# A change to a kernel

A Trainium2 kernel in raw Bass. Each change is traced through the code before it is run; then its result is given, and at the end why.

## The inputs

From the reference program:

~~~python
D_MODEL = 1024
BATCH = 1
SEQ = 1024
DEPTH = 1
DEC_BATCH = 1
DEC_SEQ = 64
PAST_LEN = 512
CHUNK = 64
Q_BLOCK = 128
H_FOX = 8
HD_FOX = 64
D_FOX = H_FOX * HD_FOX
D_CONV = 512
CONV_WIDTH = 31
CONV_STATE = CONV_WIDTH - 1
H_MEM = 4
HD_MEM = 128
D_MEM = H_MEM * HD_MEM
N_MEM = 256
N_BRANCH = 3
PEER_HEADS = 8
PEER_NKEYS = 128
PEER_N = PEER_NKEYS * PEER_NKEYS
PEER_DK = 256
PEER_TOPK = 16
PEER_TOK_BLOCK = 128
EPS = 1e-6
OFF_Q = 0
OFF_K = OFF_Q + D_FOX
OFF_V = OFF_K + D_FOX
OFF_F = OFF_V + D_FOX
OFF_GLU = OFF_F + H_FOX
OFF_MQ = OFF_GLU + 2 * D_CONV
OFF_G = OFF_MQ + D_MEM
IN_COLS = OFF_G + N_BRANCH * D_MODEL
kernel_name = 'fox_conformer_memory_peer_stream_step'
_drawn_inputs = setup_inputs
def setup_inputs(seed: int = 0) -> dict:
    key = jax.random.key(seed)
    ks = iter(jax.random.split(key, 40))
    def nrm(shape, scale):
        return jax.random.normal(next(ks), shape, jnp.float32) * scale
    def gain(shape):
        return 1.0 + nrm(shape, 0.05)
    L = DEPTH
    return {
        'x_prompt': nrm((BATCH, SEQ, D_MODEL), 1.0),
        'x_sample': nrm((DEC_BATCH, DEC_SEQ, D_MODEL), 1.0),
        'mem_prompt': nrm((BATCH, N_MEM, D_MODEL), 1.0),
        'cache_fox_k': nrm((L, DEC_BATCH, PAST_LEN, H_FOX, HD_FOX), 1.0),
        'cache_fox_v': nrm((L, DEC_BATCH, PAST_LEN, H_FOX, HD_FOX), 1.0),
        'cache_fox_logf': jax.nn.log_sigmoid(2.5 + nrm((L, DEC_BATCH, PAST_LEN, H_FOX), 0.5)),
        'cache_conv': nrm((L, DEC_BATCH, CONV_STATE, D_CONV), 0.5),
        'cache_mem_k': nrm((L, DEC_BATCH, N_MEM, H_MEM, HD_MEM), 1.0),
        'cache_mem_v': nrm((L, DEC_BATCH, N_MEM, H_MEM, HD_MEM), 1.0),
        'norm1_w': gain((L, D_MODEL)),
        'w_in': nrm((L, D_MODEL, IN_COLS), D_MODEL ** -0.5),
        'b_forget': 2.5 + nrm((L, H_FOX), 0.5),
        'fox_q_norm': gain((L, HD_FOX)),
        'fox_k_norm': gain((L, HD_FOX)),
        'w_fox_o': nrm((L, D_FOX, D_MODEL), D_FOX ** -0.5),
        'w_dw': nrm((L, CONV_WIDTH, D_CONV), CONV_WIDTH ** -0.5),
        'b_dw': nrm((L, D_CONV), 0.02),
        'conv_ln_w': gain((L, D_CONV)),
        'conv_ln_b': nrm((L, D_CONV), 0.02),
        'w_conv_o': nrm((L, D_CONV, D_MODEL), D_CONV ** -0.5),
        'mem_norm_w': gain((L, D_MODEL)),
        'w_mem_kv': nrm((L, D_MODEL, 2 * D_MEM), D_MODEL ** -0.5),
        'mem_q_norm': gain((L, HD_MEM)),
        'mem_k_norm': gain((L, HD_MEM)),
        'w_mem_o': nrm((L, D_MEM, D_MODEL), D_MEM ** -0.5),
        'w_out': nrm((L, D_MODEL, D_MODEL), D_MODEL ** -0.5),
        'norm2_w': gain((L, D_MODEL)),
        'peer_w_q': nrm((L, D_MODEL, PEER_HEADS * PEER_DK), D_MODEL ** -0.5),
        'peer_keys1': nrm((L, PEER_HEADS, PEER_NKEYS, PEER_DK // 2), (PEER_DK // 2) ** -0.5),
        'peer_keys2': nrm((L, PEER_HEADS, PEER_NKEYS, PEER_DK // 2), (PEER_DK // 2) ** -0.5),
        'peer_u': nrm((L, PEER_N, D_MODEL), D_MODEL ** -0.5),
        'peer_v': nrm((L, PEER_N, D_MODEL), 0.3),
    }
def setup_inputs(seed=0):
    import zlib
    import numpy as np
    out = dict(_drawn_inputs(seed))
    spreads = {}
    factors = {'cache_fox_logf': 21.532,
     'fox_q_norm': 4.113,
     'b_dw': 2.803,
     'conv_ln_b': 4.258,
     'mem_q_norm': 7.335}
    for name, (base, spread) in spreads.items():
        noise = np.random.default_rng([zlib.crc32(name.encode()), seed]).standard_normal(out[name].shape)
        drawn = base * np.exp(spread * noise) if base else spread * noise
        out[name] = __import__('jax').numpy.asarray(drawn.astype(out[name].dtype))
    for name, factor in factors.items():
        out[name] = (out[name] * factor).astype(out[name].dtype)
    return out
~~~

## The kernel

This version passes the check below. Parts that the changes do not touch are left out, as marked.

~~~python
from contextlib import ExitStack
import concourse.bass as bass
from concourse import mybir
F32 = mybir.dt.float32
F32R = mybir.dt.float32r
U32 = mybir.dt.uint32
ALU = mybir.AluOpType
ACT = mybir.ActivationFunctionType
AX = mybir.AxisListType.X
P = 128
D = 1024
KC = D // P
SEQ = 1024
NT = SEQ // P
SAM = 64
SAMPLE = NT
PAST = 512
TOK = SEQ + P
HF, DF = 8, 64
HM, DM = 4, 128
NMEM = 256
# ... lines 22 to 25 left out
NH, NK, TOPK = 8, 128, 16
# ... lines 27 to 33 left out
S0 = 1
BANK = 512
CONV_OUT = SEQ + HIST + SAM
class Chain:
    def __init__(self, eng, sem):
        self.eng, self.sem, self.n = eng, sem, 0
        self.taken = 0
    def step(self, ins):
# ... lines 42 to 50 left out
class Phase:
    def __init__(self, nc, tag, side=None):
        self.nc, self.tag, self.side, self.started = nc, tag, side, []
        self.stack = ExitStack()
    def __enter__(self):
        self.stack.enter_context(self.nc.cleanup_on_exit())
        return self
    def __exit__(self, *a):
        return self.stack.__exit__(*a)
    def sb(self, name, shape, dt=F32):
        return self.stack.enter_context(self.nc.sbuf_tensor(f"{self.tag}_{name}", shape, dt, side=self.side))
    def banks(self, name, n):
        return self.stack.enter_context(self.nc.psum_tensor(f"{self.tag}_{name}_ps", [P, n, BANK], F32))
    def sem(self, name, start=S0):
        sem = self.nc.alloc_semaphore(name=f"{self.tag}_{name}")
        if start:
            self.started.append(sem)
        return sem
    def start(self):
        engines = (self.nc.sync, self.nc.gpsimd, self.nc.scalar, self.nc.tensor, self.nc.vector)
        for k, sem in enumerate(self.started):
            engines[k % len(engines)].sem_inc(sem, S0)
# ... lines 73 to 78 stand in the diff
IN_CHUNKS = ("g0", "mk", "g1", "mv", "ga", "gb", "g2", "g3", "g4", "v", "g5", "q", "k", "mq")
NORMS = {"mk": DM, "q": DF, "k": DF, "mq": DM}
TURN_LAG = 2
Y_STORES = (("g3", 4), ("g4", 4), ("v", 5), ("g5", 6))
CACHED_RING = 3
class Group:
    def __init__(self, chunk, at, j=0):
        self.chunk, self.at, self.j = chunk, at, j
        self.kind = ("norm" if chunk in NORMS else "copy" if chunk in ("v", "mv") else chunk if chunk in ("ga", "gb", "f") else "gate")
        self.rows = P if chunk in ("mk", "mv") else TILE_ROWS[at] if self.kind in ("norm", "copy", "gate") else P
def front_groups():
# ... lines 90 to 93 left out
        elif name in ("ga", "gb"):
# ... lines 95 to 99 left out
    for i, g in enumerate(groups):
        g.i = i
        before = groups[:i]
        g.norm = sum(o.kind == "norm" for o in before)
        g.by_act = sum(o.kind in ("copy", "gate") for o in before)
# ... lines 105 to 111 stand in the diff
    last = {name: max(g.i for g in groups if g.chunk == name) for name in IN_CHUNKS + ("f",)}
    column = {"q": 0, "k": HF * DF, "v": 2 * HF * DF, "ga": C_GLU, "gb": C_GLU + DC, "mq": C_MQ}
    column.update({f"g{n}": C_G + n * BANK for n in range(GATES // BANK)})
    ROW_RING = 3
# ... lines 116 to 122 stand in the diff
        with nc.sbuf_tensor("front_mem_T_upper", [P, KC, NMEM], F32R) as mh, nc.sbuf_tensor("front_mem_T_lower", [P, KC, NMEM], F32R) as ml:
            pass
        aT = p.sb("conv_input_T", [P, CT, 2 * HIST + SEQ + SAM])
        taps = p.sb("conv_taps", [P, CT, CW])
        kept = p.sb("kept_rows", [P, ROW_RING, BANK])
        rows = p.sb("norm_rows", [P, ROW_RING, BANK])
        glu = p.sb("glu_gate", [P, 2, BANK])
        squares = p.sb("squares", [P, BANK])
        sums = p.sb("head_sums", [P, 2, BANK // DF])
# ... lines 132 to 134 left out
        bias = p.sb("forget_bias", [HF, 1])
# ... lines 136 to 145 left out
        past_T, suffix, ones = (kept[0:HF, k, :] for k in range(ROW_RING))
# ... lines 147 to 154 left out
        s_raw, s_wh, s_wl = p.sems("w_in_sbuf", KC), p.sem("w_upper"), p.sem("w_lower")
        s_group = p.sem("group_done")
        s_kept, s_kout = p.sem("rows_kept"), p.sems("rows_stored", ROW_RING)
        s_sq, s_ss, s_rs, s_ri, s_scaled, s_norm = (p.sem(n) for n in ("squares", "sums", "roots", "scales", "scaled", "normed"))
        s_nout = p.sems("normed_stored", ROW_RING)
        s_turn, s_turnk, s_tout = p.sem("turned"), p.sem("turned_kept"), p.sems("turned_stored", 2)
        s_a = p.sem("conv_input")
# ... lines 162 to 167 stand in the diff
        mem_x = io["mem_prompt"][0].rearrange("(t p) d -> t p d", p=P)
        x_p = io["x_prompt"][0].rearrange("(t p) d -> t p d", p=P)
        by_rows = lambda name: io[name].rearrange("l b (t p) h d -> (l b t) p (h d)", p=P)
# ... lines 171 to 174 left out
        def rows_of(xi):
            return TILE_ROWS[xi] if xi <= NT else P
# ... lines 177 to 185 left out
        turn_index = {g.i: (g.norm if g.chunk == "mk" else CACHED + g.norm) for g in norm_groups}
        p.start()
        with nc.Block() as block:
            @block.sync
            def _(sp):
# ... lines 191 to 193 left out
                def load_w(ci):
                    name = IN_CHUNKS[ci]
                    if ci:
                        sp.wait_ge(s_wl, S0 + KC * ci)
# ... lines 198 to 215 left out
                sp.dma_start(bias[:], io["b_forget"][0].rearrange("(h o) -> h o", o=1)).then_inc(s_bias, 16)
                sp.dma_start(fw[:], io["w_in"][0, :, 3 * HF * DF:C_GLU].rearrange("(k p) n -> p k n", p=P)).then_inc(s_fw, 16)
# ... lines 218 to 236 left out
                def store_turned(ti, dst, n, halves):
                    sp.wait_ge(s_turnk, S0 + ti + 1)
                    if halves:
                        for k in range(2):
                            sp.dma_start(dst[k::2].rearrange("h d t -> d h t"), stage[k * DF:(k + 1) * DF, ti % 2, :, 0:n]).then_inc(s_tout[ti % 2], 16)
                    else:
                        for k in range(2):
                            sp.dma_start(dst[2 * k:2 * k + 2].rearrange("h d t -> d h t"), stage[:, ti % 2, 2 * k:2 * k + 2, 0:n]).then_inc(s_tout[ti % 2], 16)
# ... lines 245 to 256 left out
                def store_past():
                    sp.wait_ge(s_pkey, S0 + 1)
                    sp.dma_start(scr["kT"][:, DF, SEQ:SEQ + PAST], past_T).then_inc(s_decout, 16)
                    for at in range(0, SEQ + PAST + SAM, BANK):
                        n = min(BANK, SEQ + PAST + SAM - at)
                        sp.dma_start(scr["kT"][:, DF + 1, at:at + n], ones[:, 0:n]).then_inc(s_decout, 16)
                    for at, n in SPANS:
                        sp.dma_start(scr["qT"][:, DF, at:at + n], ones[:, 0:n]).then_inc(s_decout, 16)
                def store_decay():
                    sp.wait_ge(s_krow, S0 + 1)
                    sp.dma_start(scr["kT"][:, DF, 0:SEQ], key_row[:, 0:SEQ]).then_inc(s_decout, 16)
                    sp.dma_start(scr["kT"][:, DF, SEQ + PAST:SEQ + PAST + SAM], key_row[:, SEQ:]).then_inc(s_decout, 16)
                    sp.dma_start(scr["qT"][:, DF + 1, 0:SEQ + SAM], run).then_inc(s_decout, 16)
# ... lines 270 to 275 stand in the diff
                        load_w(ci + 1)
                    if g.i == first["gb"]:
                        store_past()
                    store(g)
                    if (g.chunk, g.at) in Y_STORES:
                        j = Y_STORES.index((g.chunk, g.at))
                        sp.wait_ge(s_y, S0 + j + 1)
                        sp.dma_start(scr["y"][j], y[:, j % 2, :]).then_inc(s_yout[j % 2], 16)
# ... lines 284 to 290 left out
                    if 0 <= i < PAST // P:
                        store_turned(MEMS + i, scr["kT"][:, 0:DF, SEQ + i * P:SEQ + (i + 1) * P], P, True)
                    elif PAST // P <= i < CACHED:
                        j = i - PAST // P
                        store_turned(MEMS + i, scr["mkT"][1, :, :, j * P:(j + 1) * P], P, False)
                    if 0 <= i < CACHED - CACHED_RING:
# ... lines 297 to 302 stand in the diff
                sp.wait_ge(s_endout, S0 + 32)
                for b in range(2):
                    sp.wait_ge(s_yout[b], S0 + 16 * CT // 2)
                for b in range(ROW_RING):
                    sp.wait_ge(s_nout[b], S0 + 16 * stored(b, len(norm_groups)))
# ... lines 308 to 313 stand in the diff
                pool.memset(c.causal[:], 0.0).then_inc(s_zero, 1)
                pool.wait_ge(s_zero, S0 + 2)
                pool.affine_select(out=c.ident[:], in_=c.ident[:], compare_op=ALU.not_equal, fill=1.0, base=0,
                                   pattern=[[-1, P]], channel_multiplier=1).then_inc(s_ident, 1)
                pool.affine_select(out=c.causal[:], in_=c.causal[:], compare_op=ALU.is_ge, fill=MASKED, base=0,
                                   pattern=[[-1, P]], channel_multiplier=1).then_inc(s_ident, 1)
                for ci in range(len(IN_CHUNKS)):
                    b = ci % 2
                    if ci >= 2:
                        pool.wait_ge(s_group, S0 + last[IN_CHUNKS[ci - 2]] + 1)
                    for k in range(KC):
                        pool.wait_ge(s_raw[k], S0 + 16 * (ci + 1))
                        pool.tensor_copy(wh[b][:, k, :], raw[:, k, :]).then_inc(s_wh, 1)
                        pool.wait_ge(s_wh, S0 + KC * ci + k + 1)
                        pool.tensor_tensor(wl[b][:, k, :], raw[:, k, :], wh[b][:, k, :].bitcast(F32), ALU.subtract).then_inc(s_wl, 1)
# ... lines 329 to 334 left out
            def _(pe):
                pe.wait_ge(s_ident, S0 + 1)
                pe.wait_ge(s_vec, S0 + 16 * 5)
                pe.transpose(pC[:, 1, 0:V_ROWS], rows[0:V_ROWS, 0, 0:P], c.ident[0:V_ROWS, 0:V_ROWS]).then_inc(s_cturn, 1)
# ... lines 339 to 346 left out
                def bank_free(i):
# ... lines 348 to 350 left out
                    if o.kind == "norm":
                        pe.wait_ge(s_scaled, S0 + o.norm + 1)
# ... lines 353 to 356 left out
                def group(g):
                    ci = IN_CHUNKS.index(g.chunk) if g.kind != "f" else 0
                    b, bank = ci % 2, g.i % NB
# ... lines 360 to 364 left out
                    for k in range(KC):
                        if g.i == first[g.chunk] and g.kind != "f":
                            pe.wait_ge(s_wl, S0 + KC * ci + k + 1)
# ... lines 368 to 438 left out
            def _(act):
# ... lines 440 to 446 left out
                def upper(xi):
# ... lines 448 to 454 left out
                    for k in range(KC):
                        ins = act.activation(turned_x(xi, "upper")[:, k, :], pT[:, 2 * (xi % 2) + k // 4, k % 4 * P:k % 4 * P + n], ACT.Copy,
                                             scale=c.vec[:, v0 + k:v0 + k + 1])
# ... lines 458 to 460 left out
                def take(g):
                    bank = g.i % NB
                    act.wait_ge(s_group, S0 + g.i + 1)
                    if g.kind == "norm":
# ... lines 465 to 469 left out
                        act.activation(sums[0:g.rows, m % 2, 0:heads], sums[0:g.rows, m % 2, 0:heads], ACT.Sqrt, scale=1.0 / NORMS[g.chunk],
                                       bias=c.eps[0:g.rows, 0:1]).then_inc(s_rs, 1)
# ... lines 472 to 483 left out
                    elif g.kind == "gb":
                        _, n = SPANS[g.at]
# ... lines 486 to 519 left out
            def _(dve):
# ... lines 521 to 529 left out
                def lower(xi):
# ... lines 531 to 533 left out
                    for k in range(KC):
                        ins = dve.scalar_tensor_tensor(turned_x(xi, "lower")[:, k, :], pT[:, 2 * (xi % 2) + k // 4, k % 4 * P:k % 4 * P + n],
# ... lines 536 to 539 left out
                def take(g):
                    if g.kind == "norm":
                        m, bank, head = g.norm, g.i % NB, NORMS[g.chunk]
# ... lines 543 to 596 left out
                def logf_rows():
# ... lines 598 to 600 left out
                    dve.tensor_copy(logf[0:SAM, NT, :], pT[0:SAM, 3, NT * HF:(NT + 1) * HF]).then_inc(s_lrows, 1)
# ... lines 602 to 606 left out
                def conv():
                    t = Chain(dve, s_tap)
                    dve.wait_ge(s_a, S0 + len(SPANS) * CT)
                    dve.wait_ge(s_decout, S0 + 16 * 13)
                    for j in range(CT):
# ... lines 612 to 615 left out
                        for k in range(1, CW):
                            ins = dve.scalar_tensor_tensor(yj, a[:, k:k + CONV_OUT], taps[:, j, k:k + 1], yj, ALU.mult, ALU.add)
# ... lines 618 to 638 left out
                dve.wait_ge(s_group, S0 + last["mv"] + 1)
# ... lines 640 to 653 left out
FOX_UNITS, MEM_UNITS = HF * (NT + 1), HM * (NT + 1)
UNITS = FOX_UNITS + MEM_UNITS
PROBS = 3
COLUMNS = 8
FOX_AHEAD, MEM_AHEAD = 2, 4
class Unit:
    def __init__(self, n):
        self.n, self.head, self.tile = n, n // (NT + 1), n % (NT + 1)
        self.fox = n < FOX_UNITS
        self.h = self.head if self.fox else self.head - HF
        self.b = self.head % 2
        self.rows = TILE_ROWS[self.tile]
        self.q_at = self.tile * P
        sample = self.tile == SAMPLE
        if self.fox:
            self.k_at, self.keys = (SEQ, PAST + SAM) if sample else (0, (self.tile + 1) * P)
            self.blocks = [(NT + j, P) for j in range(PAST // P)] + [(NT + PAST // P, SAM)] if sample else [(j, P) for j in range(self.tile + 1)]
        else:
            self.k_at, self.keys = NMEM * sample, NMEM
            self.blocks = [(NMEM // P * sample + j, P) for j in range(NMEM // P)]
        self.part = 2 if sample else self.tile // 4
        self.span = 3 * self.head + self.part
        self.col = 0 if sample else self.tile % 4 * P
        self.groups = [self.blocks[i:i + 4] for i in range(0, len(self.blocks), 4)]
        self.first, self.last = self.tile in (0, 4, SAMPLE), self.tile in (3, 7, SAMPLE)
class Span:
    def __init__(self, units):
        u = units[-1]
        self.n, self.fox, self.h, self.b, self.head, self.part = u.span, u.fox, u.h, u.b, u.head, u.part
        self.at, self.cols = units[0].q_at, sum(v.rows for v in units)
        self.blocks = [(vt, keys, units[j - 4 * self.part].col if self.fox and self.part < 2 and j > 4 * self.part else 0)
                       for j, (vt, keys) in enumerate(u.blocks)]
        self.groups = sum(len(v.groups) for v in units)
def attention_plan():
    units = [Unit(n) for n in range(UNITS)]
    step = -FOX_AHEAD
    for u in units:
        step = max(step, u.n - (FOX_AHEAD if u.fox else MEM_AHEAD))
        u.step, u.col_at = step, u.n % COLUMNS
        u.banks = [2 * (u.n % 2), 2 * (u.n % 2) + 1] if u.fox else [u.n % 4]
        u.slot, u.at = (u.n % PROBS, 0) if u.fox else (u.n // 2 % PROBS, u.n % 2 * BANK)
        before = units[:u.n]
# ... lines 696 to 705 left out
def blocks_at(n, spans):
    head, tile = n // (NT + 1), n % (NT + 1)
    now = []
    if 4 <= tile < SAMPLE and head < HF + HM:
        s = spans[3 * head]
        now.append((s, [b for b in range(len(s.blocks)) if b * 4 // len(s.blocks) == tile - 4]))
    for h, place in ((head, tile - SAMPLE), (head - 1, tile + 1)):
        if 0 <= h < HF + HM and 0 <= place < 4:
            s = spans[3 * h + 1]
            now.append((s, [b for b in range(len(s.blocks)) if b * 4 // len(s.blocks) == place]))
    if tile == 3 and head:
        s = spans[3 * head - 1]
# ... lines 718 to 734 stand in the diff
    END = UNITS + 4
# ... lines 736 to 749 stand in the diff
        with nc.Block() as block:
            @block.sync
            def _(sp):
# ... lines 753 to 755 left out
                m_p = io["mem_v_prompt"][0, 0].rearrange("(t p) h d -> h p t d", p=P)
                m_c = io["cache_mem_v"][0, 0].rearrange("(t p) h d -> h p t d", p=P)
                def load(head):
# ... lines 759 to 765 stand in the diff
                        h = head - HF
                        sp.dma_start(qT[b][:], scr["mqT"][h, :, 0:SEQ + SAM]).then_inc(s_in[b], 16)
                        sp.dma_start(kT[b][:, 0:NMEM], scr["mkT"][0, h]).then_inc(s_in[b], 16)
                        sp.dma_start(kT[b][:, NMEM:2 * NMEM], scr["mkT"][1, h]).then_inc(s_in[b], 16)
                    if head >= 2:
                        sp.wait_ge(s_sums, S0 + 3 * (head - 1))
                    if head < HF:
                        sp.wait_ge(s_ones, S0 + 2)
                        cols = slice(b * DF, (b + 1) * DF)
                        sp.dma_start(v[b][:, 0:NT, cols], v_p[head]).then_inc(s_v[b], 16)
                        sp.dma_start(v[b][:, NT:NT + n_past, cols], v_c[head]).then_inc(s_v[b], 16)
                        sp.dma_start(v[b][0:SAM, NT + n_past, cols], v_s[head]).then_inc(s_v[b], 16)
# ... lines 778 to 785 left out
            def rows_of(u):
                return probs[u.slot][0:u.rows, u.at:u.at + u.keys]
            def scores_of(u):
                return S[0:u.rows, u.banks[0]:u.banks[-1] + 1, :].rearrange("p a n -> p (a n)")[:, 0:u.keys]
            @block.gpsimd
            def _(pool):
                pool.memset(v[0][:, :, DF:], 1.0).then_inc(s_ones, 1)
# ... lines 793 to 800 stand in the diff
                    K = DF + 2 if u.fox else DM
                    loads = lambda head: 16 * sum(2 if o < HF else 3 for o in range(head % 2, head + 1, 2))
                    if u.tile == 0:
                        pe.wait_ge(s_in[u.b], S0 + loads(u.head))
# ... lines 805 to 824 stand in the diff
                            at = (vt - u.blocks[0][0]) * P
                            ins = pe.transpose(T[0:keys, g % 2, k * P:k * P + u.rows], probs[u.slot][0:u.rows, u.at + at:u.at + at + keys],
                                               c.ident[0:u.rows, 0:u.rows])
                        ins.then_inc(s_turn, 1)
                def sums(s, some):
                    if 0 in some:
                        for e in range(2):
                            pe.wait_ge(s_kept[e], S0 + kept(s.until, e))
                        pe.wait_ge(s_o, S0 + max(0, s.n - 1))
                        if s.part == 0:
                            pe.wait_ge(s_v[s.b], S0 + 16 * sum(3 if o < HF else 2 for o in range(s.b, s.head + 1, 2)))
                    for i in some:
                        vt, keys, at = s.blocks[i]
                        ins = pe.matmul(O[:, s.n % 2, at:s.cols], v[s.b][0:keys, vt, :], pT[s.part][0:keys, i, at:s.cols],
                                        start=(i == 0), stop=(i == len(s.blocks) - 1), skip_group_check=True)
                        if i == len(s.blocks) - 1:
                            ins.then_inc(s_sums, 1)
# ... lines 842 to 849 left out
            def keep(eng, copy, u, e):
                for k, (g, blocks) in enumerate(zip(u.group, u.groups)):
                    if g % 2 == e:
                        keys = blocks[0][1]
                        eng.wait_ge(s_turn, S0 + g + 1)
                        eng.wait_ge(s_sums, S0 + max(0, u.span - 2))
                        copy(pT[u.part][0:keys, 4 * k:4 * k + len(blocks), u.col:u.col + u.rows],
                             T[0:keys, e, :].rearrange("p (k t) -> p k t", t=P)[:, 0:len(blocks), 0:u.rows]).then_inc(s_kept[e], 1)
            @block.scalar
            def _(act):
                def exps(u):
                    k = u.col_at
# ... lines 862 to 876 stand in the diff
            @block.vector
            def _(dve):
                def maxes(u):
# ... lines 880 to 913 stand in the diff
U_RING, V_RING = 8, 8
GROUP = 4
COLS = 32
# ... lines 917 to 933 left out
class Weights:
    def __init__(self, phase, name, source):
        self.source, self.pieces = source, source.shape[0] // P
        self.buf = phase.sb(name, [P, self.pieces, source.shape[1]])
        self.ready = phase.sem(f"{name}_in_sbuf")
    def load(self, sp):
        for k in range(self.pieces):
# ... lines 941 to 957 stand in the diff
        self.keysT = sb("keys_T", [P, 2 * NH, NK])
        self.stats, self.mv, self.std, self.rstd = sb("ln_stats", [P, 6]), sb("ln_mean_var", [P, 2]), sb("ln_std", [P, 1]), sb("ln_scale", [P, 1])
        self.ss, self.root, self.inv = sb("x2_sum", [P, 1]), sb("x2_root", [P, 1]), sb("x2_scale", [P, 1])
        self.idx, self.g = sb("expert_idx", [P, HEADS_AHEAD, TOPK], U32), sb("expert_gate", [P, HEADS_AHEAD, TOPK])
        self.twins = sb("twin_identity", [P, SAM])
        self.twin_idx, self.twin_g = sb("twin_idx", [P, HEADS_AHEAD, TOPK // 2], U32), sb("twin_gate", [P, HEADS_AHEAD, TOPK // 2])
        self.dots, self.gl, self.wt = (sb(n, [P, COLS]) for n in ("dots", "gelu", "weights"))
        self.qs, self.qT = sb("q", [P, 2 * NK]), sb("q_T", [P, 2, P])
        self.top, self.topi, self.topf = sb("side_top", [P, 2, TOPK]), sb("side_idx", [P, 2, TOPK], U32), sb("side_idx_f", [P, 2, TOPK])
        self.hot = sb("one_hot", [P, 2 * TOPK * TOPK])
        self.best, self.pos = sb("best", [P, TOPK]), sb("best_pos", [P, TOPK], U32)
        self.split, self.splitf = sb("pos_split", [P, 2, TOPK], U32), sb("pos_split_f", [P, 2, TOPK])
        self.pick, self.iota = sb("picked", [P, 2 * TOPK]), sb("iota", [P, TOPK])
        self.ebias, self.ex, self.esum, self.einv = sb("exp_bias", [P, 1]), sb("exps", [P, TOPK]), sb("exp_sum", [P, 1]), sb("exp_scale", [P, 1])
        with Lent(nc, None) as lent:
            self.foxT, self.memT = lent.sb("fox_T", [P, DC // P, SEQ + SAM]), lent.sb("mem_T", [P, HM, SEQ + SAM])
            lent.sem = p.sem
            self.w_branch = {n: Weights(lent, f"w_{n}_o", io[f"w_{n}_o"][0]) for n in ("fox", "mem", "conv")}
        self.u = [sb(f"u_rows{k}", [P, D]) for k in range(U_RING)]
        self.v = [sb(f"v_rows{k}", [P, D]) for k in range(V_RING)]
        self.x2.append(sb("x2_1", [P, D]))
# ... lines 979 to 985 stand in the diff
        self.w_q = [Weights(p, "w_q_low", io["peer_w_q"][0][:, 0:half])]
        with Lent(nc, "right") as lent:
            self.y, self.m = ([lent.sb(f"{n}{b}", shape) for b in range(2)] for n, shape in (("merge_y", [P, CT, P]), ("merged", [P, D])))
            self.gates = [lent.sb(f"gates{k}", [P, D]) for k in range(2)]
            self.yn, self.convT = lent.sb("y_normed", [P, DC]), lent.sb("conv_T", [P, CT, P])
            self.mT0, self.gain0 = lent.sb("merged_T_0", [P, KC, P]), lent.sb("norm2_gain_0", [P, D])
        self.w_q.append(Weights(p, "w_q_high", io["peer_w_q"][0][:, half:2 * half]))
def merge_and_experts(nc, io, scr, c, L, p):
    h2, h2T, x2, mT, gain, keysT = L.h2, L.h2T, L.x2, L.mT, L.gain, L.keysT
    ss, root, inv, idx, g, twins, twin_idx, twin_g = L.ss, L.root, L.inv, L.idx, L.g, L.twins, L.twin_idx, L.twin_g
    dots, gl, wt, diag, qs, qT, u, v = L.dots, L.gl, L.wt, L.diag, L.qs, L.qT, L.u, L.v
    top, topi, topf, hot = L.top, L.topi, L.topf, L.hot
# ... lines 998 to 1017 left out
    s_sq, s_root, s_inv = p.sem("x2_squares"), p.sem("x2_root"), p.sem("x2_scale")
# ... lines 1019 to 1025 left out
    with nc.Block() as block:
        @block.sync
        def _(sp):
            def load_y(t):
                n, at = TILE_ROWS[t], SEQ + HIST if t == SAMPLE else t * P
                sp.wait_ge(s_yturn, S0 + max(0, t - 1))
                sp.dma_start(y[t % 2][:, :, 0:n], scr["y"].rearrange("j p t -> p j t")[:, :, at:at + n]).then_inc(s_yin[t % 2], 16)
# ... lines 1033 to 1038 left out
            def load_x(t):
                halves = [io["x_sample"][0]] * 2 if t == SAMPLE else [x_p[t, 0:SAM, :], x_p[t, SAM:P, :]]
                for k, half in enumerate(halves):
                    sp.dma_start(x2[t % 2][k * SAM:(k + 1) * SAM, :], half).then_inc(s_x[t % 2], 16)
# ... lines 1043 to 1053 left out
            for t in range(NT + 1):
# ... lines 1055 to 1059 left out
                if t:
                    sp.wait_ge(s_merged, S0 + t + 1)
                    sp.dma_start(scr["m"][t, 0:n, :], m[t % 2][0:n, :]).then_inc(s_mout[t % 2], 16)
                if t == SAMPLE:
                    sp.dma_start(scr["m"][t, n:P, :], m[t % 2][0:n, :]).then_inc(s_mout[t % 2], 16)
# ... lines 1065 to 1068 left out
            def load_merged(t):
                sp.wait_ge(s_hturn, S0 + t)
                sp.wait_ge(s_place, S0 + t)
                sp.dma_start(h2[:], scr["m"][t]).then_inc(s_m, 16)
# ... lines 1073 to 1083 left out
            sp.dma_start(io["y_sample"][0], x2[SAMPLE % 2][0:SAM, :]).then_inc(s_yout, 16)
            sp.wait_ge(s_yout, S0 + 16 * (NT + 1))
        @block.gpsimd
        def _(pool):
# ... lines 1088 to 1090 left out
            def rows_of(n):
                H, j = head_of(n)
                return (twin_idx if H >= NH * NT else idx)[:, H % HEADS_AHEAD, j:j + 1]
            for n in range(STEPS + V_LAG):
                if n < STEPS:
# ... lines 1096 to 1103 left out
                    pool.indirect_dma_start(u[n % U_RING][:], None, io["peer_u"][0],
                                            bass.IndirectOffsetOnAxis(ap=rows_of(n), axis=0)).then_inc(s_u[n % U_RING], 16)
# ... lines 1106 to 1112 left out
        def _(pe):
# ... lines 1114 to 1233 left out
            for n in range(STEPS):
                t, (H, j) = tile_of(n), head_of(n)
                at = n - (tile_end(t - 1) if t else 0)
                step = j if t < SAMPLE else 2 * j
# ... lines 1238 to 1262 left out
        def _(act):
# ... lines 1264 to 1273 left out
            def silu(t):
# ... lines 1275 to 1277 left out
                for k in range(BK):
                    ins = act.activation(convT[:, k, 0:n], pYT[:, k * P:k * P + n], ACT.Silu,
                                         scale=c.vec[:, V_LNW + k:V_LNW + k + 1], bias=c.vec[:, V_LNB + k:V_LNB + k + 1])
# ... lines 1281 to 1306 left out
            def diagonals(G):
                act.wait_ge(s_wt, S0 + G + 1)
                for n in range(GROUP * G, GROUP * (G + 1)):
# ... lines 1310 to 1312 left out
                    act.activation(diag[n % DIAGS][:, 0:rows], twins[:] if rows == SAM else c.ident[:], ACT.Copy,
                                   scale=wt[:, n % COLS:n % COLS + 1]).then_inc(s_diag, 1)
            def gelu(G):
                cols = slice(GROUP * G % COLS, GROUP * G % COLS + GROUP)
# ... lines 1317 to 1372 left out
        def _(dve):
# ... lines 1374 to 1377 left out
            pairs = lambda ap: ap.rearrange("p (m a) -> p m a", a=TOPK)
# ... lines 1379 to 1478 left out
            def total(t):
                rows = SAM if t == SAMPLE else P
                dve.wait_ge(s_sum, S0 + tile_end(t))
                dve.tensor_tensor(x2[t % 2][0:rows, :], acc[0:rows, :, :].rearrange("p a n -> p (a n)"),
                                  x2[t % 2][0:rows, :], ALU.add).then_inc(s_y, 1)
# ... lines 1484 to 1487 left out
            def weights(G):
                H, j = head_of(GROUP * G)
                cols = slice(GROUP * G % COLS, GROUP * G % COLS + GROUP)
# ... lines 1491 to 1497 left out
                dve.tensor_tensor(wt[:, cols], gl[:, cols], gates, ALU.mult).then_inc(s_wt, 1)
            def norm_y(t):
# ... lines 1500 to 1506 left out
                dve.reciprocal(rstd[0:n, :], std[0:n, :]).then_inc(s_rstd, 1)
                dve.wait_ge(s_rstd, S0 + t + 1)
                dve.wait_ge(s_ynT, S0 + t)
                dve.tensor_scalar(yn[0:n, :], pY[0:n, :], mv[0:n, 0:1], rstd[0:n, 0:1], ALU.subtract, ALU.mult).then_inc(s_yn, 1)
            sums = Chain(dve, s_msum)
            def gated(t, br):
# ... lines 1513 to 1519 left out
                for h in range(2):
                    cols = slice(h * BANK, (h + 1) * BANK)
                    gate_of, dst = gates[r % 2][0:n, cols], m[t % 2][0:n, cols]
                    dve.wait_ge(s_prod, S0 + 2 * r + h + 1)
                    dve.tensor_tensor(gate_of if br else dst, pP[0:n, h, :], gate_of, ALU.mult).then_inc(s_used, 1)
# ... lines 1525 to 1528 left out
                dve.sem_inc(s_gused[r % 2], 1)
                if br == 2:
                    dve.sem_inc(s_merged, 1)
# ... lines 1532 to 1581 left out
def build(nc, io):
    scr = {name: nc.dram_tensor(f"scr_{name}", shape, F32).ap() for name, shape in (
        ("qT", (HF, DF + 2, TOK)), ("kT", (HF, DF + 2, PAST + TOK)),
        ("mqT", (HM, DM, TOK)), ("mkT", (2, HM, DM, NMEM)), ("gates", (NT + 1, P, GATES)),
        ("y", (CT, P, CONV_OUT)), ("m", (NT + 1, P, D)))}
    with ExitStack() as stack:
        c = Constants()
        c.ident = stack.enter_context(nc.sbuf_tensor("identity", [P, P], F32))
# ... lines 1590 to 1598 stand in the diff
       "cache_mem_k", "cache_mem_v", "norm1_w", "w_in", "b_forget", "fox_q_norm", "fox_k_norm", "w_fox_o",
       "w_dw", "b_dw", "conv_ln_w", "conv_ln_b", "w_conv_o", "mem_norm_w", "w_mem_kv", "mem_q_norm", "mem_k_norm",
       "w_mem_o", "w_out", "norm2_w", "peer_w_q", "peer_keys1", "peer_keys2", "peer_u", "peer_v")
# ... lines 1602 to 1607 left out
    arrays, io = {}, {}
# ... lines 1609 to 1611 left out
        io[name] = nc.dram_tensor(f"in_{name}", a.shape, _mybir.dt.from_np(a.dtype), kind="ExternalInput").ap()
    for name, shape in OUTS:
        io[name] = nc.dram_tensor(f"out_{name}", shape, F32, kind="ExternalOutput").ap()
# ... lines 1615 to 1617 left out
~~~

## The check

Each version is built for the chip and then run in the instruction-level simulator with its race detector on. The run must end, and the outputs must be finite and agree with the reference within bounds. A version can fail by a data race, a semaphore race, a deadlock, NaN or inf, wrong values, a read of memory that it has not written, or a refusal by the build. The simulator fills memory that was never written with NaN and refuses most reads of bytes that still belong to an earlier tile. The race detector takes semaphore waits and drains, with what follows from them, as order. Queue order serves between TensorE's matmuls and transposes, except in the row-tile case below; on another engine it does not order a compute instruction's write after an earlier compute instruction's read, whatever the distance. It also counts as data races, when nothing orders them, two engines on one PSUM bank and 32-partition quadrant, reads included; two matmuls from different row tiles of one tiling mode into one bank and quadrant; and two Pool instructions in which different Q7 cores both read or both write the same 16 partitions, the cores being counted from each operand's start partition. A wait on an engine's compute instruction covers its earlier compute instructions. Most reads of SBUF or PSUM bytes last written under another tensor's name are refused, padding included.

## Change 1, to the kernel above

~~~diff
--- before.py
+++ after.py
@@ -73,6 +73,15 @@
         self.nc.all_engine_barrier()
     def sems(self, name, n, start=S0):
         return [self.sem(f"{name}{i}", start) for i in range(n)]
+class Lent:
+    def __init__(self, nc, side):
+        self.nc, self.side, self.stack = nc, side, ExitStack()
+    def __enter__(self):
+        return self
+    def __exit__(self, *a):
+        return self.stack.__exit__(*a)
+    def sb(self, name, shape, dt=F32):
+        return self.stack.enter_context(self.nc.sbuf_tensor(name, shape, dt, side=self.side))
 V_NORM1, V_MEMNORM, V_LNW, V_LNB, V_BDW, V_ROWS = 0, 8, 16, 20, 24, 28
 TILE_ROWS = [P] * NT + [SAM]
 SPANS = ((0, BANK), (BANK, BANK), (SEQ, SAM))
@@ -105,7 +114,7 @@
         g.kept = sum(o.kind in ("copy", "gate", "ga", "gb") for o in before)
         g.span = sum(o.kind == "gb" for o in before)
     return groups
-def front(nc, io, scr, c):
+def front(nc, io, scr, c, head_qT, head_kT):
     groups = front_groups()
     NB, XS, MEMS = 4, NT + 1 + NMEM // P, NMEM // P
     first = {name: next(g.i for g in groups if g.chunk == name) for name in IN_CHUNKS + ("f",)}
@@ -116,7 +125,9 @@
     with Phase(nc, "front") as p:
         xh, xl = (p.sb(f"x_T_{n}", [P, KC, SEQ + SAM], F32R) for n in ("upper", "lower"))
         wh, wl = ([p.sb(f"w_{n}{b}", [P, KC, BANK], F32R) for b in range(2)] for n in ("upper", "lower"))
+        p.side = "right"
         raw = p.sb("w_raw", [P, KC, BANK])
+        p.side = None
         fw, fh, fl = p.sb("f_w", [P, KC, HF]), p.sb("f_upper", [P, KC, HF], F32R), p.sb("f_lower", [P, KC, HF], F32R)
         y = p.sb("x_and_conv_y", [P, 2, CONV_OUT])
         x = [y[:, b, 0:D] for b in range(2)]
@@ -162,6 +173,7 @@
         s_fgt, s_dec, s_abs, s_exp, s_log, s_logf = (p.sem(n) for n in ("forget_logits", "decay_step", "decay_abs", "decay_exp", "decay_log", "logf"))
         s_pturn, s_lturn, s_lrows, s_pkey, s_krow, s_decout = (p.sem(n) for n in (
             "past_turned", "logf_turned", "logf_rows", "past_keys", "key_row", "decay_stored"))
+        s_first = p.sem("first_head_in_sbuf")
         s_eturn, s_ends, s_endout = p.sem("ends_turned"), p.sem("ends_kept"), p.sem("ends_stored")
         s_tap, s_y, s_yout = p.sem("conv_tap"), p.sem("conv_done"), p.sems("conv_stored", 2)
         CACHED = PAST // P + MEMS
@@ -270,6 +282,14 @@
                     sp.wait_ge(s_lrows, S0 + 1)
                     sp.dma_start(io["fox_logf_prompt"][0, 0].rearrange("(t p) h -> p t h", p=P), logf[:, 0:NT, :]).then_inc(s_decout, 16)
                     sp.dma_start(io["fox_logf_sample"][0, 0], logf[0:SAM, NT, :]).then_inc(s_decout, 16)
+                def load_first():
+                    done = turn_index[last["k"]] + 1
+                    for b in range(2):
+                        sp.wait_ge(s_tout[b], S0 + 32 * ((done + 1 - b) // 2))
+                    sp.wait_ge(s_decout, S0 + 16 * 13)
+                    sp.wait_ge(s_wl, S0 + KC * len(IN_CHUNKS))
+                    sp.dma_start(head_qT[0:DF + 2, :], scr["qT"][0, :, 0:SEQ + SAM]).then_inc(s_first, 16)
+                    sp.dma_start(head_kT[0:DF + 2, :], scr["kT"][0, :, 0:SEQ + PAST + SAM]).then_inc(s_first, 16)
                 for g in groups:
                     ci = IN_CHUNKS.index(g.chunk) if g.kind != "f" else 0
                     if g.i == first[g.chunk] and 0 < ci < len(IN_CHUNKS) - 1:
@@ -297,6 +317,8 @@
                         load_cached(i + CACHED_RING)
                     if g.i == last["gb"]:
                         store_decay()
+                    if (g.chunk, g.at) == ("mq", 6):
+                        load_first()
                 for g in norm_groups[-TURN_LAG - 1:]:
                     store_norm_turned(g)
                 sp.wait_ge(s_decout, S0 + 16 * 13)
@@ -308,6 +330,7 @@
                     sp.wait_ge(s_kout[b], S0 + 16 * sum(g.kind in ("copy", "gate") and g.by_act % ROW_RING == b for g in groups))
                 for b in range(2):
                     sp.wait_ge(s_tout[b], S0 + 32 * ((CACHED + len(norm_groups) + 1 - b) // 2))
+                sp.wait_ge(s_first, S0 + 32)
             @block.gpsimd
             def _(pool):
                 pool.memset(c.ident[:], 0.0).then_inc(s_zero, 1)
@@ -718,17 +741,15 @@
         now.append((s, list(range(len(s.blocks)))))
     return now
 class AttentionBuffers:
-    def __init__(self, lent):
+    def __init__(self, lent, first_head):
         def sb(name, shape, dt=F32):
             return lent.sb(f"attn_{name}", shape, dt)
-        self.qT = [sb(f"q_T{b}", [P, SEQ + SAM]) for b in range(2)]
-        self.kT = [sb(f"k_T{b}", [P, SEQ + PAST + SAM]) for b in range(2)]
+        pairs = [(sb(f"q_T{b}", [P, SEQ + SAM]), sb(f"k_T{b}", [P, SEQ + PAST + SAM])) for b in range(2)]
+        self.qT, self.kT = [first_head[0], pairs[1][0]], [first_head[1], pairs[1][1]]
         self.v = [sb(f"v{b}", [P, NT + PAST // P + 1, P]) for b in range(2)]
         self.probs = [sb(f"probs{k}", [P, 2 * BANK]) for k in range(PROBS)]
         self.pT = [sb(f"probs_T{k}", shape) for k, shape in enumerate(([P, NT // 2, BANK], [P, NT, BANK], [P, PAST // P + 1, SAM]))]
         self.top, self.total, self.inv = (sb(n, [P, COLUMNS]) for n in ("row_max", "row_sum", "row_scale"))
-        self.scale = sb("sum_scale", [P, BANK])
-        self.masks = [sb(n, [P, P], F32R) for n in ("one_of", "causal")]
 def attention(nc, io, scr, c, late):
     units, spans = attention_plan()
     n_past = PAST // P
@@ -736,14 +757,13 @@
     with Phase(nc, "attn") as p:
         bufs, foxT, memT = late.attention, late.foxT, late.memT
         qT, kT, v, probs, pT = bufs.qT, bufs.kT, bufs.v, bufs.probs, bufs.pT
-        top, total, inv, scale = bufs.top, bufs.total, bufs.inv, bufs.scale
-        one_of, causal = bufs.masks
+        top, total, inv = bufs.top, bufs.total, bufs.inv
         S, T, O = p.banks("scores", 4), p.banks("turned", 2), p.banks("out", 2)
-        s_ones, s_masks = p.sem("ones"), p.sem("masks_rounded")
+        s_ones, s_masked = p.sem("ones"), p.sem("masked")
         s_in, s_v = p.sems("queries_and_keys_in_sbuf", 2), p.sems("values_in_sbuf", 2)
         s_scores, s_max, s_exp, s_inv, s_scaled = (p.sem(n) for n in ("scored", "max", "exp", "row_scale", "scaled"))
         s_turn, s_kept = p.sem("probs_turned"), p.sems("probs_T_kept", 2)
-        s_sums, s_recip, s_o = p.sem("summed"), p.sem("sum_scale"), p.sem("out_kept")
+        s_mscaled, s_sums, s_o = p.sem("memory_scaled"), p.sem("summed"), p.sem("out_kept")
         def kept(count, engine):
             return (count + 1 - engine) // 2
         p.start()
@@ -759,7 +779,9 @@
                     b = head % 2
                     if head >= 2:
                         sp.wait_ge(s_scores, S0 + (NT + 1) * (head - 1))
-                    if head < HF:
+                    if head == 0:
+                        sp.sem_inc(s_in[b], 32)
+                    elif head < HF:
                         sp.dma_start(qT[b][0:DF + 2, :], scr["qT"][head, :, 0:SEQ + SAM]).then_inc(s_in[b], 16)
                         sp.dma_start(kT[b][0:DF + 2, :], scr["kT"][head, :, 0:SEQ + PAST + SAM]).then_inc(s_in[b], 16)
                     else:
@@ -793,8 +815,8 @@
                 pool.memset(v[1][:, :, 0:DF], 1.0).then_inc(s_ones, 1)
                 for u in units[FOX_UNITS:]:
                     k = u.col_at
-                    pool.wait_ge(s_inv, S0 + u.n - FOX_UNITS + 1)
-                    pool.tensor_scalar(rows_of(u), rows_of(u), inv[0:u.rows, k:k + 1], None, ALU.mult).then_inc(s_scaled, 1)
+                    pool.wait_ge(s_inv, S0 + u.n + 1)
+                    pool.tensor_scalar(rows_of(u), rows_of(u), inv[0:u.rows, k:k + 1], None, ALU.mult).then_inc(s_mscaled, 1)
             @block.tensor
             def _(pe):
                 def scores(u):
@@ -805,20 +827,15 @@
                     pe.wait_ge(s_exp, S0 + u.banks_after)
                     for at in range(0, u.keys, BANK):
                         n = min(BANK, u.keys - at)
-                        end = u.fox and at + n == u.keys
                         bank = u.banks[at // BANK]
                         ins = pe.matmul(S[0:u.rows, bank, 0:n], qT[u.b][0:K, u.q_at:u.q_at + u.rows], kT[u.b][0:K, u.k_at + at:u.k_at + at + n],
-                                        start=True, stop=not end)
-                        if end:
-                            if u.n == 0:
-                                pe.wait_ge(s_masks, S0 + 2)
-                            ins = pe.matmul(S[0:u.rows, bank, n - u.rows:n], one_of[:, 0:u.rows], causal[:, 0:u.rows], start=False, stop=True)
+                                        start=True, stop=True)
                     ins.then_inc(s_scores, 1)
                 def turn(u):
                     if u.fox:
-                        pe.wait_ge(s_exp, S0 + u.n + 1)
+                        pe.wait_ge(s_scaled, S0 + u.n + 1)
                     else:
-                        pe.wait_ge(s_scaled, S0 + u.n - FOX_UNITS + 1)
+                        pe.wait_ge(s_mscaled, S0 + u.n - FOX_UNITS + 1)
                     for g, blocks in zip(u.group, u.groups):
                         pe.wait_ge(s_kept[g % 2], S0 + g // 2)
                         for k, (vt, keys) in enumerate(blocks):
@@ -862,15 +879,19 @@
                     act.wait_ge(s_max, S0 + u.n + 1)
                     if u.probs_after:
                         act.wait_ge(s_turn, S0 + units[u.probs_after - 1].group[-1] + 1)
-                    if u.fox:
-                        act.activation(rows_of(u), scores_of(u), ACT.Exp, bias=top[0:u.rows, k:k + 1]).then_inc(s_exp, 1)
-                    else:
-                        act.wait_ge(s_inv, S0 + max(0, u.n - COLUMNS - FOX_UNITS + 1))
-                        act.activation(rows_of(u), scores_of(u), ACT.Exp, bias=top[0:u.rows, k:k + 1],
-                                       accum_out=total[0:u.rows, k:k + 1]).then_inc(s_exp, 1)
+                    act.wait_ge(s_inv, S0 + max(0, u.n - COLUMNS + 1))
+                    act.activation(rows_of(u), scores_of(u), ACT.Exp, bias=top[0:u.rows, k:k + 1],
+                                   accum_out=total[0:u.rows, k:k + 1]).then_inc(s_exp, 1)
+                def scaled(u):
+                    k = u.col_at
+                    act.wait_ge(s_inv, S0 + u.n + 1)
+                    act.activation(rows_of(u), rows_of(u), ACT.Copy, scale=inv[0:u.rows, k:k + 1]).then_inc(s_scaled, 1)
                 for n in range(-FOX_AHEAD, UNITS):
                     if n >= 0:
                         keep(act, lambda dst, src: act.activation(dst, src, ACT.Copy), units[n], 0)
+                    for u in units[:FOX_UNITS]:
+                        if u.step + 1 == n:
+                            scaled(u)
                     for u in units:
                         if u.step == n:
                             exps(u)
@@ -880,34 +901,36 @@
                     k = u.col_at
                     dve.wait_ge(s_scores, S0 + u.n + 1)
                     dve.wait_ge(s_exp, S0 + max(0, u.n - COLUMNS + 1))
+                    if u.fox:
+                        own = scores_of(u)[:, u.keys - u.rows:u.keys]
+                        dve.tensor_tensor(own, own, c.causal[0:u.rows, 0:u.rows], ALU.add).then_inc(s_masked, 1)
+                        dve.wait_ge(s_masked, S0 + u.n + 1)
                     dve.tensor_reduce(top[0:u.rows, k:k + 1], scores_of(u), AX, ALU.max, negate=True).then_inc(s_max, 1)
                 def row_scale(u):
                     k = u.col_at
                     dve.wait_ge(s_exp, S0 + u.n + 1)
-                    dve.wait_ge(s_scaled, S0 + max(0, u.n - COLUMNS - FOX_UNITS + 1))
+                    o = u.n - COLUMNS
+                    if o >= FOX_UNITS:
+                        dve.wait_ge(s_mscaled, S0 + o - FOX_UNITS + 1)
+                    elif o >= 0:
+                        dve.wait_ge(s_scaled, S0 + o + 1)
                     dve.reciprocal(inv[0:u.rows, k:k + 1], total[0:u.rows, k:k + 1]).then_inc(s_inv, 1)
                 def out(s):
                     dve.wait_ge(s_sums, S0 + s.n + 1)
                     if s.fox:
-                        mine, ones = slice(s.b * DF, (s.b + 1) * DF), slice((1 - s.b) * DF, (2 - s.b) * DF)
-                        dve.wait_ge(s_o, S0 + s.n)
-                        dve.reciprocal(scale[mine, 0:s.cols], O[ones, s.n % 2, 0:s.cols]).then_inc(s_recip, 1)
-                        dve.wait_ge(s_recip, S0 + s.n + 1)
-                        dve.tensor_tensor(foxT[mine, s.h // 2, s.at:s.at + s.cols], O[mine, s.n % 2, 0:s.cols], scale[mine, 0:s.cols], ALU.mult)\
-                            .then_inc(s_o, 1)
+                        mine = slice(s.b * DF, (s.b + 1) * DF)
+                        dve.tensor_copy(foxT[mine, s.h // 2, s.at:s.at + s.cols], O[mine, s.n % 2, 0:s.cols]).then_inc(s_o, 1)
                     else:
                         dve.tensor_copy(memT[:, s.h, s.at:s.at + s.cols], O[:, s.n % 2, 0:s.cols]).then_inc(s_o, 1)
-                dve.tensor_copy(one_of[:], c.ident[:]).then_inc(s_masks, 1)
-                dve.tensor_copy(causal[:], c.causal[:]).then_inc(s_masks, 1)
                 for n in range(-FOX_AHEAD, END):
                     if 0 <= n < UNITS:
                         keep(dve, lambda dst, src: dve.tensor_copy(dst, src), units[n], 1)
                     for u in units:
+                        if u.step + 1 == n:
+                            row_scale(u)
+                    for u in units:
                         if u.step == n:
                             maxes(u)
-                    for u in units[FOX_UNITS:]:
-                        if u.step + 1 == n:
-                            row_scale(u)
                     for s, some in blocks_at(n, spans):
                         if len(s.blocks) - 1 in some:
                             out(s)
@@ -941,17 +964,8 @@
             sp.dma_start(self.buf[:, k, :], self.source[k * P:(k + 1) * P, :]).then_inc(self.ready, 16)
     def wait(self, eng):
         eng.wait_ge(self.ready, S0 + 16 * self.pieces)
-class Lent:
-    def __init__(self, nc, side):
-        self.nc, self.side, self.stack = nc, side, ExitStack()
-    def __enter__(self):
-        return self
-    def __exit__(self, *a):
-        return self.stack.__exit__(*a)
-    def sb(self, name, shape, dt=F32):
-        return self.stack.enter_context(self.nc.sbuf_tensor(name, shape, dt, side=self.side))
 class Late:
-    def __init__(self, nc, io, p):
+    def __init__(self, nc, io, p, first_head):
         self.p = p
         sb = p.sb
         self.h2, self.h2T, self.x2 = sb("h2", [P, D]), sb("h2_T", [P, KC, P]), [sb("x2_0", [P, D])]
@@ -979,7 +993,7 @@
         self.mT, self.gain = sb("merged_T", [P, KC, P]), sb("norm2_gain", [P, D])
         self.diag = [sb(f"diag{k}", [P, P]) for k in range(DIAGS)]
         with Lent(nc, "right") as lent:
-            self.attention = AttentionBuffers(lent)
+            self.attention = AttentionBuffers(lent, first_head)
         p.side = "right"
         half = NH // 2 * 2 * NK
         self.w_out = Weights(p, "w_out", io["w_out"][0])
@@ -1590,9 +1604,11 @@
         c.vec = stack.enter_context(nc.sbuf_tensor("feature_vectors", [P, V_ROWS], F32))
         c.causal = stack.enter_context(nc.sbuf_tensor("causal_mask", [P, P], F32))
         c.eps = stack.enter_context(nc.sbuf_tensor("eps", [P, 1], F32))
-        front(nc, io, scr, c)
+        with Lent(nc, "right") as lent:
+            first_head = lent.sb("first_q_T", [P, SEQ + SAM]), lent.sb("first_k_T", [P, SEQ + PAST + SAM])
+        front(nc, io, scr, c, *first_head)
         with Phase(nc, "late") as p:
-            late = Late(nc, io, p)
+            late = Late(nc, io, p, first_head)
             attention(nc, io, scr, c, late)
             merge_and_experts(nc, io, scr, c, late, p)
 INS = ("x_prompt", "x_sample", "mem_prompt", "cache_fox_k", "cache_fox_v", "cache_fox_logf", "cache_conv",
~~~

### Trace

1. Hunks in order.
- `Lent` moves up unchanged.
- `front` takes `head_qT, head_kT`. `raw` moves to the right side.
- `s_first` and `load_first` are new: two DMAs at ("mq", 6) and a closing wait of S0+32.
- `AttentionBuffers` takes `first_head` for buffer 0 and drops `scale` and `masks`.
- Semaphores: `s_masks` and `s_recip` go, `s_masked` and `s_mscaled` come. `s_scaled` now belongs to ACT.
- Head 0's loads become `sp.sem_inc(s_in[b], 32)`.
- Pool waits `s_inv` at u.n+1. PE loses the mask matmul.
- ACT gains an accumulator for every unit and `scaled(u)`.
- DVE adds the mask in PSUM, runs `row_scale` for every unit, and `out` becomes a copy.
- `build` allocates `first_head` in a `Lent` that closes before `front`.

2. Does `first_head` share bytes with `raw`? The `Lent` exits before `front(...)`, so the right side is empty when `raw` is made. `raw` takes 8·512·4 = 16384 bytes a partition. `first_q_T` takes 1088·4 = 4352 and `first_k_T` 1600·4 = 6400, 10752 together. They overlap. `load_first` waits `s_wl` at S0 + 8·14 = S0+112. That is Pool's last subtract, which reads `raw[:, 7, :]` for chunk 13. Earlier copies are on the same engine and are covered, and each `raw` DMA was waited on through `s_raw`. No printed line writes `raw` after chunk 13. The overwrite is ordered.

3. Does `attn_q_T1` or another late tensor land on `first_head`? In `Late`, `Lent(nc, "right")` starts from an empty right side. `pairs` allocates q_T0, k_T0, q_T1, k_T1, with the first two sizes equal to 4352 and 6400. The placeholders therefore sit exactly on `first_head` and keep later attention buffers off it. `attn_q_T0` is never accessed, so name and bytes agree. Head 0 reads K = DF+2 = 66 rows; `head_qT[0:DF + 2, :]` wrote those 66. Memory head 8 writes all 128 rows before reading them, with kT columns 0:512, and its reads stay below 512.

4. Are the scratch bytes complete when `load_first` reads them? MEMS = 2 and CACHED = 4+2 = 6. mk turns are 0,1, cached turns 2..7, and q starts at 6+2 = 8. With nine q and nine k groups, the last k turn is 25, so done = 26, and each ring waits S0 + 32·13. The past keys are turns 2..5, inside the prefix. For the decay rows, `store_past` makes 1+4+3 = 8 DMAs and `store_decay` makes 3+2 = 5, hence 13, all issued by the end of gb, well before mq.

5. Could later mq stores fill `s_tout` early? Turn 26 uses ring 0, as 24 did. Its store waits `s_turnk`, whose copy rewrites `stage` slot 0, which turn 24's DMAs read. The copy's own wait on `s_tout` is in left-out lines. The copy needs that wait to reuse the slot, and with it turn 24's 32 increments precede any from 26. Nothing printed contradicts this.

6. Can SP block itself? The tail `norm_groups[-TURN_LAG - 1:]` leaves three stores for the end, so the loop runs three norm groups behind. At mq tile 6, if tiles run upward, it has issued through mq tile 3, beyond the last k. `load_w` for mq goes out at the first k group (ci = 12 < 13). A stored mq group already implies that all of `s_wl` was reached. SP waits only for issued DMAs and finished casts. The order of tiles is unseen; the third place or later suffices.

7. `s_in[0]` for head 0: `loads(0)` = 32, met by S0+32. Head 2's DMAs wait `s_scores` ≥ S0+9, after PE has passed head 0's wait, so the increments cannot mix. The data's visibility comes from `sp.wait_ge(s_first, S0 + 32)` at the end of front.

8. Mask add on DVE. `own` starts at keys−rows: tile 0 columns 0:128; tile 7 columns 896:1024, bank 1; sample 512:576, bank 1. None crosses a bank. One operand is PSUM and one SBUF, with fp32 out, as the PSUM page of the Trainium skill demands (at most one PSUM tensor input, 4-byte writes). The add follows `s_scores` u.n+1, and PE matmuls complete in order. `s_masked` reaches S0+u.n+1 before the reduce. PE's next use of the pair waits `s_exp`, which follows `s_max`. Meanwhile ACT and PE work on the other pair. No bank meeting.

9. `stop=True` on each matmul now closes each group, and the mask matmul had been the only accumulator. The mask value is the same, added in fp32.

10. Total and inverse columns. `exps(u)` for n=8 waits `s_inv` ≥ S0+1, so `total` column 0 has been read. `row_scale` n=8 waits `s_scaled` ≥ S0+1, ACT's read of `inv` column 0. At n=79, o=71 waits `s_scaled` S0+72, the last fox increment; at n=80, o=72 waits `s_mscaled` S0+1. `scaled(u)` after its own exp is ordered through `s_inv`, because DVE waited on `s_exp`. Pool's `s_inv` wait shifted to u.n+1 matches the larger count.

11. Deadlock? Fox step is n−2. At ACT step n: keep(n), scaled(n+1), exps(n+2). DVE: keep(n), row_scale(n+1), maxes(n+2). turn(n) needs scaled(n), done at ACT step n−1, which needs row_scale(n) at DVE step n−1, which needs exp(n) at ACT step n−2. First trip: step −2 does maxes(0) and exps(0); −1 does row_scale(0), scaled(0). exps(n+2) reuses slot (n+2)%3 and needs only turn(n−1). Every dependence points backwards.

12. The boundary: units 71, 72, 73 all have step 69. Banks are 2–3, 0, 1, freed by units 69 and 70. Slot 0 for 72 and 73 needs turn(69), fed by scaled(69) at ACT step 68. At step 70, row_scale 71, 72, 73 follow exps of step 69, and scaled(71) follows. The last fox scaling is there, since unit 71's step+1 = 70. PE's loop is left out, but the old order of turn(n) against keep(n) still fits.

13. Output. P is divided by the row sum before the transpose, so O's `mine` half is final and `out` copies it; the two operands keep the same partitions (0 or 64). The removed `s_o` wait protected `scale`, which no longer exists. PE still waits `s_o` before reusing a bank of O. ACT Copy with a `[P,1]` scale in place is a legal form of `func(scale * in + bias)`.

14. Space: the front's total is unchanged, attention shrinks by 2048+1024 bytes, and semaphores rise by one in front.

15. Weighing: no fault was found. The riskiest new access is the DMA into bytes of `raw`, closed by `sp.wait_ge(s_wl, S0 + KC * len(IN_CHUNKS))`. What remains open is unseen: the stage wait and mq's tile order. The forecast is a pass.

Verdict before the run: it passes the check (chance of passing: 87 in 100).

### Result

The version passed the check. It also gave the right result on a Trainium2 chip.

## Why change 1 passed

A near version read memory that it had not written, or went out of bounds:

~~~text
RuntimeError: Attempt to read data for sbuf tensor attn_q_T0 (id: 109) accessed memory that's potentially conflicting with
  - first_q_T (line 84, 
~~~

From that version to this one (the hunks that bear on the fault; 4 others are left out):

~~~diff
--- before.py
+++ after.py
@@ -115,5 +115,5 @@
         g.span = sum(o.kind == "gb" for o in before)
     return groups
-def front(nc, io, scr, c):
+def front(nc, io, scr, c, head_qT, head_kT):
     groups = front_groups()
     NB, XS, MEMS = 4, NT + 1 + NMEM // P, NMEM // P
@@ -126,6 +126,4 @@
         xh, xl = (p.sb(f"x_T_{n}", [P, KC, SEQ + SAM], F32R) for n in ("upper", "lower"))
         wh, wl = ([p.sb(f"w_{n}{b}", [P, KC, BANK], F32R) for b in range(2)] for n in ("upper", "lower"))
-        with Lent(nc, "right") as lent:
-            head_qT, head_kT = lent.sb("first_q_T", [P, SEQ + SAM]), lent.sb("first_k_T", [P, SEQ + PAST + SAM])
         p.side = "right"
         raw = p.sb("w_raw", [P, KC, BANK])
@@ -744,9 +742,9 @@
     return now
 class AttentionBuffers:
-    def __init__(self, lent):
+    def __init__(self, lent, first_head):
         def sb(name, shape, dt=F32):
             return lent.sb(f"attn_{name}", shape, dt)
         pairs = [(sb(f"q_T{b}", [P, SEQ + SAM]), sb(f"k_T{b}", [P, SEQ + PAST + SAM])) for b in range(2)]
-        self.qT, self.kT = [q for q, _ in pairs], [k for _, k in pairs]
+        self.qT, self.kT = [first_head[0], pairs[1][0]], [first_head[1], pairs[1][1]]
         self.v = [sb(f"v{b}", [P, NT + PAST // P + 1, P]) for b in range(2)]
         self.probs = [sb(f"probs{k}", [P, 2 * BANK]) for k in range(PROBS)]
@@ -961,5 +966,5 @@
         eng.wait_ge(self.ready, S0 + 16 * self.pieces)
 class Late:
-    def __init__(self, nc, io, p):
+    def __init__(self, nc, io, p, first_head):
         self.p = p
         sb = p.sb
@@ -989,5 +994,5 @@
         self.diag = [sb(f"diag{k}", [P, P]) for k in range(DIAGS)]
         with Lent(nc, "right") as lent:
-            self.attention = AttentionBuffers(lent)
+            self.attention = AttentionBuffers(lent, first_head)
         p.side = "right"
         half = NH // 2 * 2 * NK
@@ -1600,7 +1605,9 @@
         c.causal = stack.enter_context(nc.sbuf_tensor("causal_mask", [P, P], F32))
         c.eps = stack.enter_context(nc.sbuf_tensor("eps", [P, 1], F32))
-        front(nc, io, scr, c)
+        with Lent(nc, "right") as lent:
+            first_head = lent.sb("first_q_T", [P, SEQ + SAM]), lent.sb("first_k_T", [P, SEQ + PAST + SAM])
+        front(nc, io, scr, c, *first_head)
         with Phase(nc, "late") as p:
-            late = Late(nc, io, p)
+            late = Late(nc, io, p, first_head)
             attention(nc, io, scr, c, late)
             merge_and_experts(nc, io, scr, c, late, p)
~~~

The easiest place to break is the handoff of head 0's queries and keys from `front` to `attention`. The build now makes `first_head` in a `Lent(nc, "right")` that closes at once. `load_first` writes that tensor, and `self.qT, self.kT = [first_head[0], pairs[1][0]], [first_head[1], pairs[1][1]]` makes PE read the same handle. The near version wrote `first_q_T` but kept `self.qT` built from `pairs`, so PE read `attn_q_T0`. The printed part of its message names those two tensors: the bytes were right but had been written under another name. The deciding rule is the check's, and the message applies it: most reads of SBUF or PSUM bytes last written under another tensor's name are refused.

The unused `pairs[0]` keeps the place. On the empty right side, 4352 + 6400 = 10752 bytes a partition stay reserved while `AttentionBuffers` is laid out, so no other attention buffer lands there.

The same bytes lie inside `raw` (16384 bytes) during `front`. There `sp.wait_ge(s_wl, S0 + KC * len(IN_CHUNKS))`, S0 + 112, puts the loads after Pool's last read of `raw`. `sp.wait_ge(s_first, S0 + 32)` holds the end of `front` until both loads land, so `sp.sem_inc(s_in[b], 32)` claims nothing untrue.

The trace in hindsight. The forecast was right. Step 3 decided it: the placeholders match `first_head` in place and size, and `attn_q_T0` is never accessed. Step 2 closed the overlap with `raw`, and step 7 the visibility of the data. The recount agrees: 10752 bytes, S0 + 112, thirteen `s_decout` stores, done = 26, and steps of 69 for units 71 to 73. Steps 5, 6 and 12 leaned on left-out lines: the wait before a `stage` slot is rewritten, the order of the mq tiles, and PE's loop. The pass settles them for the check, and the chip gave the right result.

To carry over. When a load is moved into an earlier phase so that a later phase finds the data on chip, check that the reader uses the very tensor handle the load wrote, that the later phase still reserves those bytes, and that the load waits for the last reader of whatever occupied them before.
